# A change to a kernel

A Trainium2 kernel in raw Bass. Each change is traced through the code before it is run; then its result is given, and at the end why.

## The inputs

From the reference program:

~~~python
D_MODEL = 1024
BATCH = 1
SEQ = 512
DEPTH = 1
GRID_W = 64
CTX_LEN = 256
RET_HEADS = 4
RET_DK = D_MODEL // RET_HEADS
RET_DV = 2 * D_MODEL // RET_HEADS
RET_CHUNK = 128
DIFF_DH = 64
DIFF_HEADS = D_MODEL // (2 * DIFF_DH)
DIFF_DV = 2 * DIFF_DH
Q_BLOCK = 128
N_EXPERTS = 32
TOP_K = 4
D_FF = D_MODEL
SWIGLU_LIMIT = 7.0
SWIGLU_ALPHA = 1.702
MOE_BLOCK = 128
ROPE_BASE = 10000.0
EPS = 1e-6
RET_QK_W = RET_HEADS * RET_DK
RET_V_W = RET_HEADS * RET_DV
DIFF_QK_W = DIFF_HEADS * 2 * DIFF_DH
DIFF_V_W = DIFF_HEADS * DIFF_DV
IN_SPLITS = (RET_QK_W, RET_QK_W, RET_V_W, RET_V_W, DIFF_QK_W, DIFF_QK_W, DIFF_V_W, D_MODEL, D_MODEL)
IN_COLS = sum(IN_SPLITS)
kernel_name = "hybrid_retention_diffattn_moe_dit_block"
_drawn_inputs = setup_inputs
def setup_inputs(seed: int = 0) -> dict:
    key = jax.random.key(seed)
    ks = jax.random.split(key, 32)
    f32 = jnp.float32
    nrm = lambda k, shape, s: jax.random.normal(k, shape, f32) * s
    decay_base = jnp.asarray(np.log(2.0 ** (5 + np.arange(RET_HEADS)) - 1.0), f32)
    return {
        "x": nrm(ks[0], (BATCH, SEQ, D_MODEL), 1.0),
        "c": nrm(ks[1], (BATCH, D_MODEL), 1.0),
        "ctx": nrm(ks[2], (BATCH, CTX_LEN, D_MODEL), 1.0),
        "c_ctx": nrm(ks[3], (D_MODEL,), 1.0),
        "norm1_g": 1.0 + nrm(ks[4], (DEPTH, D_MODEL), 0.1),
        "norm2_g": 1.0 + nrm(ks[5], (DEPTH, D_MODEL), 0.1),
        "w_mod": nrm(ks[6], (DEPTH, D_MODEL, 6 * D_MODEL), 0.5 * D_MODEL ** -0.5),
        "b_mod": nrm(ks[7], (DEPTH, 6 * D_MODEL), 0.02),
        "w_in": nrm(ks[8], (DEPTH, D_MODEL, IN_COLS), D_MODEL ** -0.5),
        "ret_decay_logit": decay_base[None, None, :] + nrm(ks[9], (DEPTH, 2, RET_HEADS), 0.1),
        "ret_norm_g": 1.0 + nrm(ks[10], (DEPTH, RET_HEADS, RET_DV), 0.1),
        "diff_q_norm_g": 1.0 + nrm(ks[11], (DEPTH, DIFF_DH), 0.1),
        "diff_k_norm_g": 1.0 + nrm(ks[12], (DEPTH, DIFF_DH), 0.1),
        "diff_lambda": nrm(ks[13], (DEPTH, 4, DIFF_DH), 0.1),
        "diff_norm_g": 1.0 + nrm(ks[14], (DEPTH, DIFF_DV), 0.1),
        "w_br_ret": nrm(ks[15], (DEPTH, RET_V_W, D_MODEL), RET_V_W ** -0.5),
        "w_br_diff": nrm(ks[16], (DEPTH, DIFF_V_W, D_MODEL), DIFF_V_W ** -0.5),
        "w_out": nrm(ks[17], (DEPTH, D_MODEL, D_MODEL), D_MODEL ** -0.5),
        "router_w": nrm(ks[18], (DEPTH, D_MODEL, N_EXPERTS), D_MODEL ** -0.5),
        "router_b": nrm(ks[19], (DEPTH, N_EXPERTS), 0.01),
        "exp_w1": nrm(ks[20], (DEPTH, N_EXPERTS, D_MODEL, 2 * D_FF), D_MODEL ** -0.5),
        "exp_b1": nrm(ks[21], (DEPTH, N_EXPERTS, 2 * D_FF), 0.02),
        "exp_w2": nrm(ks[22], (DEPTH, N_EXPERTS, D_FF, D_MODEL), D_FF ** -0.5),
        "exp_b2": nrm(ks[23], (DEPTH, N_EXPERTS, D_MODEL), 0.02),
    }
def setup_inputs(seed=0):
    import zlib
    import numpy as np
    out = dict(_drawn_inputs(seed))
    spreads = {}
    factors = {'ret_norm_g': 3.147,
     'diff_q_norm_g': 5.822,
     'diff_k_norm_g': 6.012,
     'diff_lambda': 8.0,
     'diff_norm_g': 2.776,
     'router_b': 4.099,
     'exp_b1': 8.0,
     'exp_b2': 8.0}
    for name, (base, spread) in spreads.items():
        noise = np.random.default_rng([zlib.crc32(name.encode()), seed]).standard_normal(out[name].shape)
        drawn = base * np.exp(spread * noise) if base else spread * noise
        out[name] = __import__('jax').numpy.asarray(drawn.astype(out[name].dtype))
    for name, factor in factors.items():
        out[name] = (out[name] * factor).astype(out[name].dtype)
    return out
~~~

## The kernel

This version passes the check below. Parts that the changes do not touch are left out, as marked.

~~~python
import math
from contextlib import ExitStack
import concourse.bass as bass
from concourse import mybir
F32 = mybir.dt.float32
F32R = mybir.dt.float32r
BF16 = mybir.dt.bfloat16
I32 = mybir.dt.int32
U32 = mybir.dt.uint32
ALU = mybir.AluOpType
ACT = mybir.ActivationFunctionType
AX = mybir.AxisListType
P = 128
D = 1024
KC = D // P
L = 512
LT = L // P
# ... lines 18 to 21 left out
COL = 512
KH = 4
NRAW = 2
RSLOTS = 4
NSPL = 2
ERAW = 6
ESPL = 4
AHEAD = 2
# ... lines 30 to 37 left out
N_EXPERTS = 32
TOP_K = 4
# ... lines 40 to 44 left out
MAX_BLOCKS = L * TOP_K // P - 1 + N_EXPERTS
OVER = MAX_BLOCKS - N_EXPERTS
ITEMS = MAX_BLOCKS + 2
# ... lines 48 to 63 left out
FIRST = 8
C_ID = 0
C_TRI = C_ID + P
# ... lines 67 to 70 left out
C_IOTA = C_ROPE_D + LT * 2 * DH
C_TOK = C_IOTA + N_EXPERTS
C_THR = C_TOK + LT
C_CODE = C_THR + 1
C_EXP = C_CODE + 1
C_EYE3 = C_EXP + 1
N_CONST = C_EYE3 + N_EXPERTS
# ... lines 78 to 86 left out
A_XN = 4096
A_GFB, A_GAB, A_A2B, A_SH2B = 8192, 9216, 10240, 11264
# ... lines 89 to 91 left out
A_GAP = 13312
A_RT = 15872
A_EW = 10240
A_PICK, A_SLOTS = 14336, 15360
A_XG, A_Y, A_GS, A_TH, A_AC = 0, 1024, 2048, 3072, 9216
# ... lines 97 to 109 left out
V_SEQ = ((3, 4, 5, 0, 1, 2), (3, 4, 5, 0, 1, 2))
DONE_HEADS = 8 * RET_HEADS
DONE_Q, DONE_K, DONE_V = ((DONE_HEADS + a, DONE_HEADS + b) for a, b in ((0, 13), (3, 16), (8, 21)))
DONE_OUT = DONE_HEADS + 26
# ... lines 114 to 125 left out
    first = (j if isinstance(i, int) and i == 0 else j - (MOE_N - FIRST)) % ERAW
    before = (first < MOD_SLOTS) + (first + MOD_SLOTS < MOD_N) + (first in OUT_RAW[::3])
# ... lines 128 to 134 left out
class Steps:
    def __init__(self, eng, sem, base=0):
        self.eng, self.sem, self.base, self.k = eng, sem, base, 0
    def did(self, ins):
        ins.then_inc(self.sem, 1)
        self.k += 1
    def wait(self):
        self.eng.wait_ge(self.sem, self.base + self.k)
# ... lines 143 to 151 left out
def build(nc, a, scratch):
    mod_d, h2_d, list_d, acc_d, accr_d = scratch
    ctx = ExitStack()
    with ctx:
        def sb(name, shape, dt=F32):
            return ctx.enter_context(nc.sbuf_tensor(name, shape, dt))
        def sem(name):
            return ctx.enter_context(nc.semaphore(name))
        cst = sb("cst", [P, N_CONST])
# ... lines 161 to 170 left out
        ones = sb("ones", [P, 16])
        ss = sb("ss", [P, 16])
        sm = sb("sm", [P, 16])
        rs = sb("rs", [P, 16])
# ... lines 175 to 186 left out
        small = sb("small", [P, 32])
        def F(off, *shape):
            n = 1
            for s in shape:
                n *= s
            v = ar[:, off:off + n]
            if len(shape) == 1:
                return v
            names = "abc"[:len(shape)]
            return v.rearrange("p (%s) -> p %s" % (" ".join(names), " ".join(names)),
                               **{names[k]: shape[k] for k in range(len(shape) - 1)})
        ps = ctx.enter_context(nc.psum_tensor("ps", [P, 8, 512], F32))
        psf = ps[:, :, :].rearrange("p b n -> p (b n)")
        ident = cst[:, C_ID:C_ID + P]
# ... lines 201 to 290 left out
        tile_done = sem("tile_done")
        vec2 = sem("vec2")
        rw_loaded = sem("rw_loaded")
        xn_done = sem("xn_done")
        tail = sem("tail")
        n2_sq = sem("n2_sq")
        n2_rstd = sem("n2_rstd")
        pool_t = sem("pool_t")
        n2_done = sem("n2_done")
# ... lines 300 to 303 left out
        m_ready = sem("m_ready")
        pick_ready = sem("pick_ready")
        first_ready = sem("first_ready")
        pos_done = sem("pos_done")
# ... lines 308 to 310 left out
        route_ready = sem("route_ready")
        route_step = sem("route_step")
        flag_ready = sem("flag_ready")
        items_ready = sem("items_ready")
        listed = sem("listed")
# ... lines 316 to 319 left out
        gathered = sem("gathered")
        xt_turned = sem("xt_turned")
        xt_hi = sem("xt_hi")
        xt_lo = sem("xt_lo")
        sel_ready = sem("sel_ready")
        sel_used = sem("sel_used")
        cur_ready = sem("cur_ready")
        b2_loaded = sem("b2_loaded")
        dense_ready = sem("dense_ready")
        gb_hi = sem("gb_hi")
# ... lines 330 to 336 stand in the diff
        act_turned = sem("act_turned")
# ... lines 338 to 341 left out
        b2_scaled = sem("b2_scaled")
# ... lines 343 to 347 left out
        stored = sem("stored")
# ... lines 349 to 364 left out
        items_i = sb("items_i", [1, 2 * ITEMS], I32)
        count_i = sb("count_i", [1, 2], I32)
        cur = sb("cur", [P, 2], I32)
# ... lines 368 to 374 left out
        def R(*shape):
            n = 1
            for x in shape:
                n *= x
            rt[0] += n
            assert rt[0] <= A_WORDS
            return F(rt[0] - n, *shape)
# ... lines 382 to 384 left out
        topv = R(LT, 8)
        topf = R(LT, 8)
        gate = R(LT, TOP_K)
# ... lines 388 to 394 stand in the diff
        lval = R(LT * TOP_K, 2).bitcast(I32)
        listsb = R(4 * N_EXPERTS, 2).bitcast(I32)
        allone = R(P)
        dense = R(LT, 2 + N_EXPERTS)
        slots1 = F(A_SLOTS, P)
        slots_i = F(A_SLOTS + P, P).bitcast(I32)
        earlier = F(A_SLOTS + 2 * P, LT, N_EXPERTS)
        place1 = F(A_SLOTS + 3 * P, LT, 2)
        first = F(A_SLOTS + 3 * P + 2 * LT, 2, 2)
        pad = F(A_SLOTS + 3 * P + 2 * LT + 4, 4)
        pick = F(A_PICK, LT, 2, P)
# ... lines 406 to 413 stand in the diff
        def out_columns(w, k, kq):
# ... lines 415 to 419 left out
        def _(sp):
# ... lines 421 to 530 left out
            def load_w1(e, i, j):
                if isinstance(i, int) and i == 0 and j < RSLOTS:
                    sp.wait_ge(hi_made, OUT0 - RET0 + OUT_RAW.index(j) + 1)
                    sp.wait_ge(lo_made, OUT0 - RET0 + OUT_RAW.index(j) + 1)
                elif not isinstance(i, int) or j >= ERAW:
                    sp.wait_ge(e_lo, chunk(i, j) - ERAW + 1)
                sp.dma_start(e_raw[raw_slot(i, j)], a["exp_w1"][one(e), j * P:(j + 1) * P, :].rearrange(
                    "o p n -> p (o n)")).then_inc(e_loaded[raw_slot(i, j)], 16)
            def load_w2(e, i, j, k):
                sp.wait_ge(e_lo, chunk(i, j) - ERAW + 1)
# ... lines 541 to 543 left out
            for j in range(RSLOTS - 1):
                load_w1(0, 0, j)
# ... lines 546 to 561 stand in the diff
                for j in range(FIRST):
                    load_w1(i, i, j)
                for k in range(MOE_N - FIRST):
                    load_w2(i - 1, i, FIRST + k, k)
            sp.wait_ge(items_ready, 1)
            n_items = sp.value_load(count_i[0:1, 0:1], min_val=N_EXPERTS, max_val=MAX_BLOCKS)
# ... lines 568 to 582 left out
        def _(pool):
# ... lines 584 to 610 left out
            def hold():
                pool.sem_inc(pool_tick, 1)
            def rstd(src, n, mean, st, out=None, m0=0):
                hold()
                st.did(pool.tensor_scalar(sm[:, m0:m0 + n], src, 1.0 / mean, EPS, ALU.mult, ALU.add))
                st.wait()
                return pool.tensor_tensor(out=rs[:, 0:n] if out is None else out, in0=sm[:, m0:m0 + n],
                                          in1=half[:, 0:n], op=ALU.pow)
# ... lines 619 to 631 left out
            with pool.Fori(0, GROUPS) as g:
# ... lines 633 to 640 left out
                for t in range(LT):
                    pool.wait_ge(ob_sum, at(g, LT, t + 1))
                    rstd(ss[:, 8:12], HG, 2 * DH, Steps(pool, pool_d, at(g, PD, LT + TT + t)),
                         out=rs[:, 8:12]).then_inc(ob_rstd, 1)
# ... lines 645 to 650 left out
            pool.iota(slots_i, [[1, P]], base=1, channel_multiplier=0).then_inc(ones_made, 1)
            pool.memset(low_rows[:, :], 0.0).then_inc(ones_made, 1)
            for n, r in enumerate((32, 96)):
# ... lines 654 to 662 stand in the diff
                for n in range(t * TOP_K, (t + 1) * TOP_K):
                    pool.indirect_dma_start(list_d, bass.IndirectOffsetOnAxis(ap=lrow[:, n:n + 1], axis=0),
                                            lval[:, n, :], None).then_inc(listed, 16)
            def gather(rows):
                pool.indirect_dma_start(F(A_XG, D), None, h2_d,
                                        bass.IndirectOffsetOnAxis(ap=rows, axis=0),
                                        bounds_check=L - 1, oob_is_err=False).then_inc(gathered, 16)
            firsti = first[:, :, :].bitcast(I32)
            for t in range(LT - 1):
                row_rstd(t)
            list_tile(0)
# ... lines 674 to 688 stand in the diff
            pool.wait_ge(items_ready, 1)
            pool.wait_ge(list_back, 16)
            n_items = pool.value_load(count_i[0:1, 0:1], min_val=N_EXPERTS, max_val=MAX_BLOCKS)
            def next_sel(i, e1):
                pool.wait_ge(sel_used, i + 1)
                hold()
# ... lines 695 to 701 stand in the diff
                pool.wait_ge(pool_m, i + 1)
                hold()
                gather(nxt[:, 0:1])
            def scatter(i):
                pool.wait_ge(y_out, i + 1)
                hold()
                pool.indirect_dma_start(a["out"], bass.IndirectOffsetOnAxis(ap=cur[:, 0:1], axis=0),
                                        F(A_Y, D), None, bounds_check=L - 1, oob_is_err=False,
                                        compute_op=ALU.add).then_inc(y_added, 16)
                pool.wait_ge(y_added, i * 16)
                hold()
            def item(i):
                code = pool.value_load(items_i[0:1, bass.ds(i, 1)], min_val=0, max_val=4 * N_EXPERTS - 1)
                e1 = pool.value_load(items_i[0:1, bass.ds(i + ITEMS + 1, 1)], min_val=0, max_val=N_EXPERTS - 1)
                code2 = pool.value_load(items_i[0:1, bass.ds(i + 2, 1)], min_val=0, max_val=4 * N_EXPERTS - 1)
                next_sel(i, e1)
                next_gather(i, code2)
                scatter(i)
# ... lines 720 to 734 stand in the diff
            pool.wait_ge(cur_ready, n_items)
            hold()
            for c in range(2):
# ... lines 738 to 744 stand in the diff
                pool.wait_ge(half_out, c + 1)
                hold()
                pool.indirect_dma_start(halves, bass.IndirectOffsetOnAxis(ap=half_rows[:, c:c + 1], axis=0),
                                        F(A_Y, D)[:, c * COL:(c + 1) * COL], None, bounds_check=2 * L - 1,
                                        oob_is_err=False, compute_op=ALU.add).then_inc(last_added, 16)
        @block.scalar
        def _(act):
# ... lines 752 to 996 left out
            def row_squares(t):
                act.wait_ge(xn_done, 2 * t + 2)
                if t:
# ... lines 1000 to 1005 stand in the diff
                               accum_out=gsum[:, t, 0:1]).then_inc(g_exp, 1)
            def x_columns(t, q):
# ... lines 1008 to 1011 left out
                act.activation(F(A_H2T, 2, KC, P)[:, t % 2, 4 * q:4 * q + 4, :],
# ... lines 1013 to 1019 stand in the diff
                act.wait_ge(e_loaded[s], rounds(i, j) * 16 + 16)
                act.activation(e_whi[j % ESPL], e_raw[s], ACT.Copy).then_inc(e_hi, 1)
            xthi = yhi[:, 0:2, :].rearrange("p a (k n) -> p (a k) n", n=P)
            acthi = ylo[:, 0:2, :].rearrange("p a (k n) -> p (a k) n", n=P)
            def x_high(n):
                for q in range(2):
                    act.wait_ge(xt_turned, n * 2 + q + 1)
                    act.activation(xthi[:, 4 * q:4 * q + 4, :], ps[:, q, :].rearrange("p (c n) -> p c n", c=4),
                                   ACT.Copy).then_inc(xt_hi, 1)
            def glu(i):
                act.wait_ge(e_used, chunk(i, FIRST - 1) + 1)
                act.activation(F(A_GS, D), psf[:, 2 * COL:4 * COL], ACT.Silu, scale=ALPHA).then_inc(glu_done, 1)
            def act_high(i):
                for hf in range(2):
                    act.wait_ge(act_turned, i * 2 + hf + 1)
                    act.activation(acthi[:, 4 * hf:4 * hf + 4, :], ps[:, act_bank(i, hf), :].rearrange("p (c n) -> p c n", c=4),
                                   ACT.Copy, scale=1.0 / ALPHA).then_inc(act_hi, 1)
            def item(i):
# ... lines 1038 to 1055 left out
            x_columns(1, 1)
            row_squares(2)
# ... lines 1058 to 1107 stand in the diff
            act.wait_ge(items_ready, 1)
            n_items = act.value_load(count_i[0:1, 0:1], min_val=N_EXPERTS, max_val=MAX_BLOCKS)
            extra_blocks(act, n_items, item)
# ... lines 1111 to 1115 left out
        def _(dve):
# ... lines 1117 to 1538 left out
            def scale_rows(t, c0=0, c1=2):
                cols = slice(c0 * COL, c1 * COL)
                dve.wait_ge(xn_done, 2 * t + c1)
                tl.did(V.tensor_tensor(ht[t][:, cols], xn[:, t, cols], F(A_A2B, D)[:, cols], ALU.mult))
# ... lines 1543 to 1556 left out
            iota = cst[:, C_IOTA:C_IOTA + N_EXPERTS]
            def choose(t):
# ... lines 1559 to 1568 left out
                V.tensor_scalar(topv[:, t, 4:8], topv[:, t, 0:4], topv[:, t, 0:1], None, ALU.subtract).then_inc(g_arg, 1)
                tl.wait()
                tl.did(V.tensor_tensor(of_tile(onehot, t), iota.unsqueeze(1).broadcast_to((P, TOP_K, N_EXPERTS)),
# ... lines 1572 to 1586 stand in the diff
                n0, n1 = t * TOP_K, (t + 1) * TOP_K
# ... lines 1588 to 1597 left out
                V.tensor_reduce(dense[:, t, 2:2 + N_EXPERTS], prod.rearrange("p k e -> p e k"), AX.X,
                                ALU.add).then_inc(dense_ready, 1)
# ... lines 1600 to 1606 stand in the diff
                ins.then_inc(pick_ready, 1)
            def place(t):
                n0, n1 = t * TOP_K, (t + 1) * TOP_K
                dve.wait_ge(dense_ready, t + 1)
                tl.did(V.tensor_tensor(prod, of_tile(onehot, t),
                                       ps[:, 2 * t, 64:96].unsqueeze(1).broadcast_to((P, TOP_K, N_EXPERTS)), ALU.mult))
                tl.wait()
                tl.did(V.tensor_reduce(slot[:, n0:n1], prod, AX.X, ALU.add))
                tl.wait()
                V.scalar_tensor_tensor(out=lrow[:, n0:n1], in0=slot[:, n0:n1], scalar=float(N_EXPERTS),
                                       in1=topf[:, t, 0:TOP_K], op0=ALU.mult, op1=ALU.add).then_inc(route_ready, 1)
            def lo_e(i, j):
                s = raw_slot(i, j)
                dve.wait_ge(e_hi, chunk(i, j) + 1)
                dve.wait_ge(e_loaded[s], rounds(i, j) * 16 + 16)
                V.tensor_tensor(e_wlo[j % ESPL], e_raw[s], e_whi[j % ESPL].bitcast(F32),
                                ALU.subtract).then_inc(e_lo, 1)
# ... lines 1624 to 1649 left out
            place(0)
# ... lines 1651 to 1698 stand in the diff
            actlo = ylo[:, 2:4, :].rearrange("p a (k n) -> p (a k) n", n=P)
            def x_low(n):
                for q in range(2):
                    dve.wait_ge(xt_hi, n * 2 + q + 1)
                    V.tensor_tensor(xtlo[:, 4 * q:4 * q + 4, :], ps[:, q, :].rearrange("p (c n) -> p c n", c=4),
                                    xthi[:, 4 * q:4 * q + 4, :].bitcast(F32), ALU.subtract).then_inc(xt_lo, 1)
            gs, ac = F(A_GS, D), F(A_AC, D)
            def activate(i, between):
                dve.wait_ge(e_used, chunk(i, FIRST - 1) + 1)
                V.tensor_scalar(ac, psf[:, 4 * COL:6 * COL], 1.0 - LIMIT, 1.0 + LIMIT, ALU.max,
                                ALU.min).then_inc(moe_step, 1)
                between()
                dve.wait_ge(glu_done, i + 1)
                dve.wait_ge(moe_step, i + 1)
                V.scalar_tensor_tensor(out=ac, in0=gs, scalar=GLU_TOP, in1=ac, op0=ALU.min,
                                       op1=ALU.mult).then_inc(act_done, 1)
# ... lines 1715 to 1727 left out
            def item(i):
# ... lines 1729 to 1733 left out
                for j in range(ESPL, MOE_N - 1):
                    lo_e(i, j)
                activate(i, lambda: lo_e(i, MOE_N - 1))
                x_low(i + 1)
# ... lines 1738 to 1764 stand in the diff
            dve.wait_ge(items_ready, 1)
            n_items = dve.value_load(count_i[0:1, 0:1], min_val=N_EXPERTS, max_val=MAX_BLOCKS)
# ... lines 1767 to 1772 left out
            dve.wait_ge(cur_ready, end + 1)
# ... lines 1774 to 1779 left out
        def _(pe):
            def mm(out, lhsT, rhs, start, stop, skip=False):
                return pe.matmul(out, lhsT, rhs, start=start, stop=stop, skip_group_check=skip)
# ... lines 1783 to 2144 left out
            def logits(t, q):
                pe.wait_ge(h2_out, 2 * t + q + 1)
                for k in range(4 * q, 4 * q + 4):
                    last = mm(ps[:, 2 * t, 0:N_EXPERTS], F(A_H2T, 2, KC, P)[:, t % 2, k, :], rw[:, k, :],
                              k == 0, k == KC - 1)
# ... lines 2150 to 2167 stand in the diff
            for t in range(2):
                for c in range(2):
# ... lines 2170 to 2191 left out
            turn_rows(2, 1)
            out_part(3, 1, 0)
# ... lines 2194 to 2220 stand in the diff
            actlo = ylo[:, 2:4, :].rearrange("p a (k n) -> p (a k) n", n=P)
            def turn_x():
                for q in range(2):
                    for c in range(4):
                        k = 4 * q + c
                        last = pe.transpose(ps[:, q, c * P:(c + 1) * P], F(A_XG, D)[:, k * P:(k + 1) * P], ident)
# ... lines 2227 to 2236 stand in the diff
                                            F(A_AC, 2, COL)[:, hf, c * P:(c + 1) * P], ident)
                    last.then_inc(act_turned, 1)
# ... lines 2239 to 2245 stand in the diff
                        last = mm(ps[:, 2 + b, :], sel[r, :], bias[b % 2][r], not late, False)
                    last.then_inc(sel_used, 1)
                if not late:
                    add_bias()
                for kk in range(KC):
                    if kk:
                        pe.wait_ge(e_lo, chunk(i, kk) + 1)
                    if late and kk == KH:
                        pe.wait_ge(xt_lo, 2)
# ... lines 2255 to 2266 left out
            def down(i, at_i, j0):
                pe.wait_ge(act_lo, i * 2 + 2)
                pe.wait_ge(y_out, i + 1)
                for k in range(MOE_N - FIRST):
                    j = j0 + k
                    pe.wait_ge(e_lo, chunk(at_i, j) + 1)
                    for q in range(2):
                        kk = 2 * k + q
                        for c in range(2):
                            o = ps[:, 6 + c, :]
                            cols = slice(q * D + c * COL, q * D + (c + 1) * COL)
                            wh, wl = e_whi[j % ESPL][:, cols], e_wlo[j % ESPL][:, cols]
                            mm(o, acthi[:, kk, :], wh, kk == 0, False)
# ... lines 2280 to 2304 stand in the diff
                    pe.wait_ge(gb_out, 2 * t)
                else:
                    pe.wait_ge(gb_lo, 2)
# ... lines 2308 to 2319 stand in the diff
            end = pe.value_load(count_i[0:1, 1:2], min_val=N_EXPERTS - 1, max_val=MAX_BLOCKS - 1)
# ... lines 2321 to 2398 left out
~~~

## The check

Each version is built for the chip and then run in the instruction-level simulator with its race detector on. The run must end, and the outputs must be finite and agree with the reference within bounds. A version can fail by a data race, a semaphore race, a deadlock, NaN or inf, wrong values, a read of memory that it has not written, or a refusal by the build. The simulator fills memory that was never written with NaN and refuses most reads of bytes that still belong to an earlier tile.

## Change 1, to the kernel above

~~~diff
--- before.py
+++ after.py
@@ -330,7 +330,7 @@
         gb_lo = sem("gb_lo")
         gb_done = sem("gb_done")
         gb_out = sem("gb_out")
-        acc_init = sem("acc_init")
+        out_summed = sem("out_summed")
         glu_done = sem("glu_done")
         act_done = sem("act_done")
         moe_step = sem("moe_step")
@@ -388,7 +388,8 @@
         gsum = R(LT, 2)
         logit = R(LT, N_EXPERTS)
         onehot = R(LT * TOP_K, N_EXPERTS)
-        mask3 = R(LT, 3 * N_EXPERTS)
+        mask = R(LT, N_EXPERTS)
+        mask_sums = R(3, N_EXPERTS)
         slot = R(LT * TOP_K)
         junk32 = R(N_EXPERTS)
         lrow = R(LT * TOP_K).bitcast(I32)
@@ -406,8 +407,8 @@
         prod = F(A_SLOTS + P, TOP_K, N_EXPERTS)
         ht = [F(A_HT, 2, D)[:, 0, :], F(A_HT, 2, D)[:, 1, :]] + [
             raw[:, RSLOTS - 1, :, :].rearrange("p k n -> p (k n)")[:, k * D:(k + 1) * D] for k in range(2)]
-        b2 = F(A_GAB, D)[0:N_EXPERTS, :]
-        bias_rows = [F(A_TH, D), F(A_GAP + D, D), F(A_XN, D), F(A_XN + D, D)]
+        b2 = F(A_GAB, D)[0:3 * N_EXPERTS, :]
+        bias_rows = [F(A_TH, D), F(A_PICK, D)]
         dense3 = ylo[0:96, 0, :]
         b23 = ylo[0:96, 2:4, :].rearrange("p a n -> p (a n)")
         block = ctx.enter_context(nc.Block())
@@ -546,16 +547,16 @@
             for t in range(LT):
                 if t == LT - 1:
                     sp.wait_ge(xn_done, 2 * LT)
-                    sp.dma_start(b2, a["exp_b2"]).then_inc(b2_loaded, 16)
+                    for r in range(3):
+                        sp.dma_start(b2[r * N_EXPERTS:(r + 1) * N_EXPERTS, :], a["exp_b2"]).then_inc(b2_loaded, 16)
                 sp.wait_ge(n2_done, t + 1)
                 sp.dma_start(h2_d[t * P:(t + 1) * P, :], ht[t]).then_inc(h2_stored, 16)
+            load_w1(0, 0, RSLOTS)
             sp.wait_ge(h2_stored, 16 * LT)
-            sp.wait_ge(first_ready, 1)
-            sp.wait_ge(gathered, 16)
-            for j in range(RSLOTS - 1, ERAW):
-                load_w1(0, 0, j)
-            for t in range(LT):
-                sp.dma_start(a["out"][t * P:(t + 1) * P, :], F(A_XN, LT, D)[:, t, :]).then_inc(stored, 16)
+            sp.wait_ge(pos_done, LT)
+            load_w1(0, 0, RSLOTS + 1)
+            sp.wait_ge(xt_turned, 2)
+            load_w1(0, 0, RSLOTS - 1)
             for j in range(ERAW, FIRST):
                 load_w1(0, 0, j)
             with sp.Fori(1, N_EXPERTS) as i:
@@ -654,9 +655,14 @@
                 pool.wait_ge(ones_made, 3 + n)
                 pool.memset(low_rows[r:r + 32, :], -1.0).then_inc(ones_made, 1)
             pool.wait_ge(ones_made, 5)
+            tail_sum = Steps(pool, pool_t, LT - 1)
             def row_rstd(t):
-                pool.wait_ge(n2_sq, t + 1)
-                rstd(ss[:, t:t + 1], 1, D, Steps(pool, pool_t, t), out=rs[:, t:t + 1], m0=t).then_inc(n2_rstd, 1)
+                pool.wait_ge(n2_sq, t + 1 + t // (LT - 1))
+                if t == LT - 1:
+                    hold()
+                    tail_sum.did(pool.tensor_tensor(out=ss[:, t:t + 1], in0=ss[:, LT:LT + 1], in1=ss[:, LT + 1:LT + 2], op=ALU.add))
+                    tail_sum.wait()
+                rstd(ss[:, t:t + 1], 1, D, Steps(pool, pool_t, t + t // (LT - 1)), out=rs[:, t:t + 1], m0=t).then_inc(n2_rstd, 1)
             eye3 = cst[:, C_EYE3:C_EYE3 + N_EXPERTS]
             def list_tile(t):
                 pool.wait_ge(route_ready, t + 1)
@@ -674,15 +680,20 @@
             row_rstd(LT - 1)
             pool.tensor_copy(sel, eye3[:, 0:1].broadcast_to((P, P))).then_inc(sel_ready, 1)
             list_tile(1)
+            pool.wait_ge(b2_loaded, 48)
+            pool.wait_ge(vec2, 80)
+            hold()
+            pool.tensor_tensor(out=b2, in0=b2, in1=F(A_GFB, D)[0:3 * N_EXPERTS, :], op=ALU.mult).then_inc(b2_scaled, 1)
+            list_tile(2)
             pool.wait_ge(first_ready, 1)
             pool.wait_ge(h2_stored, 16 * LT)
-            gather(firsti[:, 0, 0:1])
-            list_tile(2)
+            hold()
+            gather(firsti[:, 1, 0:1])
+            pool.tensor_copy(cur[:, :], firsti[:, 0, :]).then_inc(cur_ready, 1)
+            pool.wait_ge(gb_hi, 1)
+            hold()
+            pool.tensor_tensor(out=b23[32:64, :], in0=b2[32:64, :], in1=b23[32:64, :].bitcast(F32), op=ALU.subtract).then_inc(gb_lo, 1)
             list_tile(3)
-            pool.tensor_copy(cur[:, :], firsti[:, 0, :]).then_inc(cur_ready, 1)
-            pool.wait_ge(xt_turned, 2)
-            pool.wait_ge(gathered, 16)
-            gather(firsti[:, 1, 0:1])
             pool.wait_ge(listed, 16 * LT * TOP_K)
             pool.dma_start(listsb[:, :, :].rearrange("p (b e) w -> p b (e w)", b=4),
                            list_d.rearrange("(b p e) w -> p b (e w)", p=P, e=N_EXPERTS)).then_inc(list_back, 16)
@@ -695,7 +706,7 @@
                 pool.tensor_copy(sel, cst[:, bass.ds(e1 + C_EYE3, 1)].broadcast_to((P, P))).then_inc(sel_ready, 1)
             def next_gather(i, code2):
                 pool.wait_ge(xt_turned, i * 2 + 4)
-                pool.wait_ge(gathered, i * 16 + 32)
+                pool.wait_ge(gathered, i * 16 + 16)
                 hold()
                 pool.tensor_copy(nxt[:, :], listsb[:, bass.ds(code2, 1), :].rearrange(
                     "p o w -> p (o w)")).then_inc(pool_m, 1)
@@ -720,15 +731,16 @@
                 pool.tensor_copy(cur[:, :], listsb[:, bass.ds(code, 1), :].rearrange(
                     "p o w -> p (o w)")).then_inc(cur_ready, 1)
             next_sel(0, 1)
-            pool.wait_ge(stored, 16 * LT)
             for t in range(LT):
+                if t == LT - 1:
+                    next_gather(0, 2)
                 pool.wait_ge(gb_out, 2 * t + 2)
                 hold()
-                pool.indirect_dma_start(a["out"], bass.IndirectOffsetOnAxis(ap=lval[:, t * TOP_K, 0:1], axis=0),
-                                        bias_rows[t], None, bounds_check=L - 1, oob_is_err=False,
-                                        compute_op=ALU.add).then_inc(acc_init, 16)
-            next_gather(0, 2)
-            pool.wait_ge(acc_init, 16 * LT)
+                xn = F(A_XN, LT, D)[:, t, :]
+                pool.tensor_tensor(out=xn, in0=xn, in1=bias_rows[t % 2], op=ALU.add).then_inc(out_summed, 1)
+                pool.wait_ge(out_summed, t + 1)
+                pool.dma_start(a["out"][t * P:(t + 1) * P, :], xn).then_inc(stored, 16)
+            pool.wait_ge(stored, 16 * LT)
             with pool.Fori(1, N_EXPERTS) as i:
                 item(i)
             extra_blocks(pool, n_items, item)
@@ -738,7 +750,7 @@
                 pool.tensor_scalar(half_rows[:, c:c + 1], cur[:, 0:1], 2.0, float(c), ALU.mult, ALU.add).then_inc(pool_m, 1)
             pool.wait_ge(pool_m, n_items + 2)
             hold()
-            pool.wait_ge(gathered, n_items * 16 + 32)
+            pool.wait_ge(gathered, n_items * 16 + 16)
             hold()
             halves = a["out"].rearrange("t (c n) -> (t c) n", c=2)
             for c in range(2):
@@ -1000,6 +1012,11 @@
                     act.wait_ge(n2_sq, t)
                 act.activation(F(A_TH, D), F(A_XN, LT, D)[:, t, :], ACT.Square,
                                accum_out=ss[:, t:t + 1]).then_inc(n2_sq, 1)
+            def half_squares(c):
+                act.wait_ge(xn_done, 2 * LT - 1 + c)
+                act.wait_ge(n2_sq, LT - 1 + c)
+                act.activation(F(A_TH, 2, COL)[:, c, :], F(A_XN, LT, D)[:, LT - 1, c * COL:(c + 1) * COL], ACT.Square,
+                               accum_out=ss[:, LT + c:LT + c + 1]).then_inc(n2_sq, 1)
             def gate_exp(t):
                 act.wait_ge(g_arg, t + 1)
                 act.activation(gate[:, t, :], topv[:, t, 4:8], ACT.Exp,
@@ -1013,7 +1030,7 @@
                                ps[:, n, :].rearrange("p (c n) -> p c n", c=4), ACT.Copy).then_inc(h2_out, 1)
             def hi_e(i, j):
                 if isinstance(i, int) and i == 0 and j < ESPL:
-                    act.wait_ge(tile_done, DONE_OUT + 2 * LT)
+                    act.wait_ge(tile_done, DONE_OUT + 2 * LT - (j < NSPL))
                 else:
                     act.wait_ge(e_used, chunk(i, j) - ESPL + 1)
                 s = raw_slot(i, j)
@@ -1058,50 +1075,49 @@
             gate_exp(1)
             x_columns(2, 0)
             x_columns(2, 1)
+            half_squares(0)
+            hi_e(0, 0)
             gate_exp(2)
             x_columns(3, 0)
-            row_squares(3)
+            hi_e(0, 1)
+            half_squares(1)
             x_columns(3, 1)
+            hi_e(0, 2)
             gate_exp(3)
-            hi_e(0, 0)
-            hi_e(0, 1)
             act.wait_ge(b_loaded, 64)
             bsrc = F(A_BSRC, D)
             act.activation(bsrc[64:128, :], bsrc[64:128, :], ACT.Identity, bias=ones[64:128, 0:1]).then_inc(bias_hi, 1)
             act.wait_ge(bias_hi, 1)
             for q in range(2):
                 act.activation(bias[q], bsrc[:, q * COL:(q + 1) * COL], ACT.Copy).then_inc(bias_hi, 1)
-            hi_e(0, 2)
-            hi_e(0, 3)
             x_high(0)
             act.wait_ge(b2_scaled, 1)
-            act.activation(b23[0:32, :], b2, ACT.Copy).then_inc(gb_hi, 1)
-            act.activation(b23[64:96, :], b2, ACT.Copy).then_inc(gb_hi, 1)
+            act.activation(b23, b2, ACT.Copy).then_inc(gb_hi, 1)
+            hi_e(0, 3)
+            hi_e(0, 4)
             act.wait_ge(route_step, 5)
             act.activation(dense3[0:32, :], ps[0:N_EXPERTS, 7, :], ACT.Copy).then_inc(gb_hi, 1)
             act.activation(dense3[32:64, :], ps[0:N_EXPERTS, 7, :], ACT.Copy).then_inc(gb_hi, 1)
             def bias_out(t):
-                if t == 2:
-                    act.wait_ge(stored, 16 * LT)
                 act.wait_ge(gb_done, t + 1)
                 if t == 0:
-                    act.wait_ge(n2_sq, LT)
+                    act.wait_ge(n2_sq, LT + 1)
+                if t >= 2:
+                    act.wait_ge(out_summed, t - 1)
                 for c in range(2):
-                    act.activation(bias_rows[t][:, c * COL:(c + 1) * COL], ps[:, 6 + c, :],
+                    act.activation(bias_rows[t % 2][:, c * COL:(c + 1) * COL], ps[:, 6 + c, :],
                                    ACT.Copy).then_inc(gb_out, 1)
-            for j in range(ESPL, FIRST - 1):
+            for j in range(ESPL + 1, FIRST):
                 hi_e(0, j)
             bias_out(0)
-            hi_e(0, FIRST - 1)
-            for t in range(1, LT):
-                bias_out(t)
-                if t < LT - 1:
-                    hi_e(1, t - 1)
+            hi_e(1, 0)
+            bias_out(1)
+            hi_e(1, 1)
+            x_high(1)
             act.activation(junk32[:, 0:1], ones[:, 0:1], ACT.Silu)
             glu(0)
-            x_high(1)
-            for j in range(LT - 2, AHEAD):
-                hi_e(1, j)
+            bias_out(2)
+            bias_out(3)
             item(1)
             with act.Fori(2, N_EXPERTS) as i:
                 item(i)
@@ -1572,15 +1588,16 @@
                                        topf[:, t, 0:TOP_K].unsqueeze(2).broadcast_to((P, TOP_K, N_EXPERTS)),
                                        ALU.is_equal))
                 tl.wait()
-                V.tensor_reduce(mask3[:, t, 0:32], of_tile(onehot, t).rearrange("p k e -> p e k"), AX.X,
+                V.tensor_reduce(mask[:, t, :], of_tile(onehot, t).rearrange("p k e -> p e k"), AX.X,
                                 ALU.add).then_inc(m_ready, 1)
-                dve.wait_ge(m_ready, 2 * t + 1)
+                dve.wait_ge(m_ready, t + 1)
                 if t == 0:
-                    tl.did(V.tensor_copy(earlier[:, 1, :], mask3[:, 0, 0:32]))
+                    tl.did(V.tensor_copy(earlier[:, 1, :], mask[:, 0, :]))
                 elif t < LT - 1:
-                    tl.did(V.tensor_tensor(earlier[:, t + 1, :], earlier[:, t, :], mask3[:, t, 0:32], ALU.add))
-                tl.did(V.tensor_copy(mask3[:, t, 32:64], mask3[:, t, 0:32]))
-                V.tensor_copy(mask3[:, t, 64:96], mask3[:, t, 0:32]).then_inc(m_ready, 1)
+                    tl.did(V.tensor_tensor(earlier[:, t + 1, :], earlier[:, t, :], mask[:, t, :], ALU.add))
+                else:
+                    V.tensor_tensor(mask_sums, earlier[:, t, :].unsqueeze(1).broadcast_to((P, 3, N_EXPERTS)),
+                                    mask[:, t, :].unsqueeze(1).broadcast_to((P, 3, N_EXPERTS)), ALU.add).then_inc(m_ready, 1)
             lvf = lval[:, :, :].bitcast(F32)
             of_tile = lambda v, t: v[:, t * TOP_K:(t + 1) * TOP_K, :]
             def gates_of(t):
@@ -1600,7 +1617,7 @@
             def pick_rows(t):
                 dve.wait_ge(pos_done, t + 1)
                 tl.did(V.scalar_tensor_tensor(out=place1[:, t, :], in0=ps[:, 2 * t, 64:66], scalar=1.0,
-                                              in1=mask3[:, t, 0:2], op0=ALU.add, op1=ALU.mult))
+                                              in1=mask[:, t, 0:2], op0=ALU.add, op1=ALU.mult))
                 tl.wait()
                 for e in range(2):
                     ins = V.tensor_scalar(pick[:, t, e, :], slots1, place1[:, t, e:e + 1], None, ALU.is_equal)
@@ -1651,48 +1668,17 @@
             pick_rows(1)
             place(1)
             shift_rows(2)
+            scale_rows(3, 0, 1)
             choose(2)
             gates_of(2)
-            scale_rows(3, 0, 1)
             new_x(1, 3)
             scale_rows(3, 1, 2)
             pick_rows(2)
+            place(2)
+            choose(3)
             shift_rows(3)
-            choose(3)
-            gates_of(3)
             pick_rows(3)
-            dve.wait_ge(route_step, 1)
-            firsti = first[:, :, :].bitcast(I32)
-            tl.did(V.tensor_scalar(pad[:, 2:4], ps[:, 1, 0:8:4], pad[:, 1:2], pad[:, 0:1], ALU.mult, ALU.add))
-            tl.did(V.tensor_copy(first[:, 0, 1:2], ps[:, 1, 2:3]))
-            tl.did(V.tensor_copy(first[:, 1, 1:2], ps[:, 1, 7:8]))
-            tl.wait()
-            V.tensor_tensor(firsti[:, :, 0:1], pad[:, 2:4].unsqueeze(2), ps[:, 1, 1:8:4].unsqueeze(2),
-                            ALU.add).then_inc(first_ready, 1)
-            place(2)
-            place(3)
             lo_e(0, 0)
-            dve.wait_ge(route_step, 2)
-            V.tensor_scalar(small[0:96, 0:1], ps[0:96, 3, 0:1], cst[0:96, C_THR:C_THR + 1], None,
-                            ALU.is_gt).then_inc(flag_ready, 1)
-            dve.wait_ge(route_step, 3)
-            tl.did(V.tensor_copy(small[0:96, 1:2], ps[0:96, 3, 0:1]))
-            tl.wait()
-            dve.wait_ge(flag_ready, 1)
-            V.tensor_scalar(small[0:96, 8:8 + OVER + 2], iota[0:96, 0:OVER + 2], small[0:96, 1:2], small[0:96, 0:1],
-                            ALU.is_equal, ALU.mult).then_inc(flag_ready, 1)
-            dve.wait_ge(route_step, 4)
-            for q in range(2):
-                tl.did(V.tensor_copy(items_i[0:1, q * ITEMS:q * ITEMS + N_EXPERTS], iota[0:1, :]))
-                tl.did(V.tensor_copy(items_i[0:1, q * ITEMS + N_EXPERTS:(q + 1) * ITEMS],
-                                     ps[0:1, 3, q * (OVER + 2):(q + 1) * (OVER + 2)]))
-            tl.did(V.tensor_scalar(count_i[0:1, 1:2], ps[0:1, 3, 2 * (OVER + 2):2 * (OVER + 2) + 1], float(N_EXPERTS - 1),
-                                   None, ALU.add))
-            V.tensor_scalar(count_i[0:1, 0:1], ps[0:1, 3, 2 * (OVER + 2):2 * (OVER + 2) + 1], float(N_EXPERTS), None,
-                            ALU.add).then_inc(items_ready, 1)
-            dve.wait_ge(b2_loaded, 16)
-            dve.wait_ge(vec2, 80)
-            V.tensor_tensor(b2, b2, F(A_GFB, D)[0:N_EXPERTS, :], ALU.mult).then_inc(b2_scaled, 1)
             xthi = yhi[:, 0:2, :].rearrange("p a (k n) -> p (a k) n", n=P)
             xtlo = yhi[:, 2:4, :].rearrange("p a (k n) -> p (a k) n", n=P)
             acthi = ylo[:, 0:2, :].rearrange("p a (k n) -> p (a k) n", n=P)
@@ -1738,27 +1724,52 @@
                 for j in range(AHEAD):
                     lo_e(i + 1, j)
             x_low(0)
-            for j in range(1, KH):
-                lo_e(0, j)
+            lo_e(0, 1)
+            gates_of(3)
+            place(3)
+            dve.wait_ge(route_step, 1)
+            V.tensor_scalar(small[0:96, 0:1], ps[0:96, 0, 0:1], cst[0:96, C_THR:C_THR + 1], None,
+                            ALU.is_gt).then_inc(flag_ready, 1)
+            lo_e(0, 2)
+            dve.wait_ge(route_step, 2)
+            firsti = first[:, :, :].bitcast(I32)
+            tl.did(V.tensor_scalar(pad[:, 2:4], ps[:, 1, 0:8:4], pad[:, 1:2], pad[:, 0:1], ALU.mult, ALU.add))
+            tl.did(V.tensor_copy(first[:, 0, 1:2], ps[:, 1, 2:3]))
+            tl.did(V.tensor_copy(first[:, 1, 1:2], ps[:, 1, 7:8]))
+            tl.wait()
+            V.tensor_tensor(firsti[:, :, 0:1], pad[:, 2:4].unsqueeze(2), ps[:, 1, 1:8:4].unsqueeze(2),
+                            ALU.add).then_inc(first_ready, 1)
+            dve.wait_ge(route_step, 3)
+            tl.did(V.tensor_copy(small[0:96, 1:2], ps[0:96, 0, 0:1]))
+            tl.wait()
+            dve.wait_ge(flag_ready, 1)
+            V.tensor_scalar(small[0:96, 8:8 + OVER + 2], iota[0:96, 0:OVER + 2], small[0:96, 1:2], small[0:96, 0:1],
+                            ALU.is_equal, ALU.mult).then_inc(flag_ready, 1)
+            lo_e(0, 3)
             dve.wait_ge(ones_made, 5)
             dve.wait_ge(bias_hi, 3)
             for q in range(2):
                 V.scalar_tensor_tensor(out=bias[q], in0=bias[q].bitcast(F32), scalar=low_rows[:, 0:1],
                                        in1=F(A_BSRC, D)[:, q * COL:(q + 1) * COL], op0=ALU.mult,
                                        op1=ALU.add).then_inc(bias_lo, 1)
-            dve.wait_ge(gb_hi, 2)
-            V.tensor_tensor(b23[32:64, :], b2, b23[0:32, :].bitcast(F32), ALU.subtract).then_inc(gb_lo, 1)
-            dve.wait_ge(gb_hi, 4)
+            dve.wait_ge(route_step, 4)
+            for q in range(2):
+                tl.did(V.tensor_copy(items_i[0:1, q * ITEMS:q * ITEMS + N_EXPERTS], iota[0:1, :]))
+                tl.did(V.tensor_copy(items_i[0:1, q * ITEMS + N_EXPERTS:(q + 1) * ITEMS],
+                                     ps[0:1, 0, q * (OVER + 2):(q + 1) * (OVER + 2)]))
+            tl.did(V.tensor_scalar(count_i[0:1, 1:2], ps[0:1, 0, 2 * (OVER + 2):2 * (OVER + 2) + 1], float(N_EXPERTS - 1),
+                                   None, ALU.add))
+            V.tensor_scalar(count_i[0:1, 0:1], ps[0:1, 0, 2 * (OVER + 2):2 * (OVER + 2) + 1], float(N_EXPERTS), None,
+                            ALU.add).then_inc(items_ready, 1)
+            lo_e(0, 4)
+            dve.wait_ge(gb_hi, 3)
             V.tensor_tensor(dense3[64:96, :], ps[0:N_EXPERTS, 7, :], dense3[0:32, :].bitcast(F32),
                             ALU.subtract).then_inc(gb_lo, 1)
-            for j in range(KH, FIRST):
+            for j in range(KH + 1, FIRST):
                 lo_e(0, j)
-            for j in range(LT - 2):
-                lo_e(1, j)
-            activate(0, lambda: None)
+            lo_e(1, 0)
             x_low(1)
-            for j in range(LT - 2, AHEAD):
-                lo_e(1, j)
+            activate(0, lambda: lo_e(1, 1))
             item(1)
             with dve.Fori(2, N_EXPERTS) as i:
                 item(i)
@@ -2150,18 +2161,27 @@
                 if q:
                     last.then_inc(lg_done, 1)
             def places(t):
-                pe.wait_ge(m_ready, 2 * t + 1)
+                pe.wait_ge(m_ready, t + 1)
                 o = ps[:, 2 * t, 64:64 + N_EXPERTS]
                 if t:
                     mm(o, allone, earlier[:, t, :], True, False)
-                mm(o, tri, mask3[:, t, 0:32], t == 0, True).then_inc(pos_done, 1)
+                mm(o, tri, mask[:, t, :], t == 0, True).then_inc(pos_done, 1)
             def first_rows(t):
-                pe.wait_ge(pick_ready, t + 1)
+                pe.wait_ge(dense_ready, t + 1)
                 for e in range(2):
                     last = mm(ps[:, 1, 4 * e:4 * e + 4], pick[:, t, e, :], dense[:, t, 0:4], t == 0 and e == 0,
                               t == LT - 1 and e == 1, True)
                 if t == LT - 1:
                     last.then_inc(route_step, 1)
+            def direct_rows(t, q):
+                pe.wait_ge(pick_ready, t + 1)
+                pe.wait_ge(n2_done, t + 1)
+                for c in range(4):
+                    k = 4 * q + c
+                    last = mm(ps[:, q, c * P:(c + 1) * P], ht[t][:, k * P:(k + 1) * P], pick[:, t, 0, :],
+                              t == 0 and c == 0, t == LT - 1 and c == 3, True)
+                if t == LT - 1:
+                    last.then_inc(xt_turned, 1)
             for t in range(2):
                 for c in (1, 0):
                     out_part(t, c, 0)
@@ -2194,27 +2214,41 @@
             logits(2, 0)
             logits(2, 1)
             turn_rows(3, 0)
-            first_rows(0)
             out_part(3, 1, 1)
-            first_rows(1)
             logits(3, 0)
             places(2)
             turn_rows(3, 1)
+            pe.wait_ge(route_ready, 1)
+            direct_rows(0, 0)
             logits(3, 1)
-            first_rows(2)
+            direct_rows(0, 1)
+            direct_rows(1, 0)
+            direct_rows(1, 1)
             places(3)
-            first_rows(3)
-            pe.wait_ge(m_ready, 2 * LT)
-            for t in range(LT):
-                last = mm(ps[0:96, 3, 0:1], mask3[:, t, :], ones[:, 0:1], t == 0, t == LT - 1)
-            last.then_inc(route_step, 1)
-            pe.wait_ge(flag_ready, 1)
-            mm(ps[0:96, 3, 0:1], tri[0:96, 0:96], small[0:96, 0:1], True, True).then_inc(route_step, 1)
-            pe.wait_ge(flag_ready, 2)
-            oh = small[0:96, 8:8 + OVER + 2]
-            mm(ps[0:1, 3, 0:OVER + 2], cst[0:96, C_CODE:C_CODE + 1], oh, True, True)
-            mm(ps[0:1, 3, OVER + 2:2 * OVER + 4], cst[0:96, C_EXP:C_EXP + 1], oh, True, True)
-            mm(ps[0:1, 3, 2 * OVER + 4:2 * OVER + 5], small[0:96, 0:1], ones[0:96, 0:1], True, True).then_inc(route_step, 1)
+            for t in range(2, LT):
+                for q in range(2):
+                    direct_rows(t, q)
+            def route(kk):
+                if kk == 0:
+                    pe.wait_ge(xt_lo, 2)
+                    pe.wait_ge(m_ready, LT + 1)
+                    mm(ps[0:96, 0, 0:1], mask_sums.rearrange("p r e -> p (r e)"), ones[:, 0:1], True, True).then_inc(route_step, 1)
+                    for t in range(LT - 1):
+                        first_rows(t)
+                elif kk == 1:
+                    first_rows(LT - 1)
+                    pe.wait_ge(flag_ready, 1)
+                    mm(ps[0:96, 0, 0:1], tri[0:96, 0:96], small[0:96, 0:1], True, True).then_inc(route_step, 1)
+                elif kk == 2:
+                    pe.wait_ge(flag_ready, 2)
+                    oh = small[0:96, 8:8 + OVER + 2]
+                    mm(ps[0:1, 0, 0:OVER + 2], cst[0:96, C_CODE:C_CODE + 1], oh, True, True)
+                    mm(ps[0:1, 0, OVER + 2:2 * OVER + 4], cst[0:96, C_EXP:C_EXP + 1], oh, True, True)
+                    mm(ps[0:1, 0, 2 * OVER + 4:2 * OVER + 5], small[0:96, 0:1], ones[0:96, 0:1], True, True).then_inc(route_step, 1)
+                    pe.wait_ge(route_ready, LT)
+                    for t in range(LT):
+                        last = pe.transpose(ps[0:N_EXPERTS, 7, t * P:(t + 1) * P], dense[:, t, 2:2 + N_EXPERTS], ident)
+                    last.then_inc(route_step, 1)
             xthi = yhi[:, 0:2, :].rearrange("p a (k n) -> p (a k) n", n=P)
             xtlo = yhi[:, 2:4, :].rearrange("p a (k n) -> p (a k) n", n=P)
             acthi = ylo[:, 0:2, :].rearrange("p a (k n) -> p (a k) n", n=P)
@@ -2227,10 +2261,11 @@
                     last.then_inc(xt_turned, 1)
             def turn_act(i):
                 pe.wait_ge(act_done, i + 1)
-                if isinstance(i, int):
+                early = isinstance(i, int) and i == 0
+                if early:
                     pe.wait_ge(gb_out, 2 * LT)
                 for hf in range(2):
-                    if not isinstance(i, int):
+                    if not early:
                         pe.wait_ge(xt_lo, i * 2 + 3 + hf)
                     for c in range(4):
                         last = pe.transpose(ps[:, act_bank(i, hf), c * P:(c + 1) * P],
@@ -2239,7 +2274,7 @@
             def up(i, between=None):
                 pe.wait_ge(sel_ready, i + 1)
                 pe.wait_ge(e_lo, chunk(i, 0) + 1)
-                late = isinstance(i, int)
+                late = isinstance(i, int) and i == 0
                 def add_bias():
                     for b in (0, 2, 1, 3):
                         r = slice(b // 2 * 64, b // 2 * 64 + 64)
@@ -2280,25 +2315,24 @@
                             mm(o, acthi[:, kk, :], wl, False, False)
                             last = mm(o, actlo[:, kk, :], wh, False, kk == KC - 1)
                     last.then_inc(e_used, 1)
-            def item(i):
-                up(i)
-                pe.wait_ge(gathered, i * 16 + 32)
+            def item(i, between=None):
+                up(i, between)
+                pe.wait_ge(gathered, i * 16 + 16)
                 pe.wait_ge(act_lo, i * 2)
                 turn_x()
                 down(i - 1, i, FIRST)
                 turn_act(i)
-            pe.wait_ge(route_ready, LT)
-            pe.wait_ge(dense_ready, LT)
-            for t in range(LT):
-                last = pe.transpose(ps[0:N_EXPERTS, 7, t * P:(t + 1) * P], dense[:, t, 2:2 + N_EXPERTS], ident)
-            last.then_inc(route_step, 1)
-            pe.wait_ge(first_ready, 1)
-            pe.wait_ge(items_ready, 1)
-            pe.wait_ge(gathered, 16)
-            turn_x()
+            pe.wait_ge(route_ready, LT - 1)
             pe.wait_ge(xt_lo, 1)
-            def bias_part(kk):
-                t = kk - 3
+            def first_block(kk):
+                if kk < 3:
+                    route(kk)
+                if kk == FIRST - 2:
+                    pe.wait_ge(items_ready, 1)
+                    pe.wait_ge(first_ready, 1)
+                    pe.wait_ge(gathered, 16)
+                    turn_x()
+                t = kk - 4
                 if not 0 <= t < LT:
                     return
                 if t:
@@ -2308,12 +2342,15 @@
                 for c in range(2):
                     last = mm(ps[:, 6 + c, :], dense3[:, t * P:(t + 1) * P], b23[:, c * COL:(c + 1) * COL], True, True)
                 last.then_inc(gb_done, 1)
-            up(0, bias_part)
-            pe.wait_ge(gathered, 32)
-            turn_x()
-            turn_act(0)
+            up(0, first_block)
+            pe.wait_ge(glu_done, 1)
+            pe.wait_ge(moe_step, 1)
             pe.wait_ge(xt_lo, 4)
-            with pe.Fori(1, N_EXPERTS) as i:
+            def first_act(kk):
+                if kk == 0:
+                    turn_act(0)
+            item(1, first_act)
+            with pe.Fori(2, N_EXPERTS) as i:
                 item(i)
             n_items = pe.value_load(count_i[0:1, 0:1], min_val=N_EXPERTS, max_val=MAX_BLOCKS)
             extra_blocks(pe, n_items, item)
~~~

### Trace

1. Hunks in order.
- Semaphore `acc_init` becomes `out_summed`.
- `mask3` becomes `mask` plus `mask_sums`. `b2` grows to 96 partitions, and `bias_rows` shrinks to two buffers, `F(A_TH, D)` and `F(A_PICK, D)`.
- SP: three `exp_b2` loads, earlier `load_w1`, and no stores of `a["out"]`.
- Pool: `row_rstd(3)` sums two halves; Pool scales `b2` and makes the low part of `b23`. The block 0 gather is dropped. `gathered` thresholds fall by 16, and `out_summed` and `stored` come from Pool.
- ACT: `half_squares`, new order of `hi_e`, one `b23` copy, `bias_out` with two buffers, `x_high(1)` before `glu(0)`.
- DVE: `choose` makes `mask_sums`; routing work moves among `lo_e(0, j)`; `x_low(1)` comes before `activate(0, ...)`.
- PE: `direct_rows` builds block 0 into banks 0 and 1, `route(kk)` uses banks 0, 1 and 7, `turn_x` for block 1 sits in `first_block`, and `turn_act(0)` moves into `item(1, ...)`.

2. `m_ready`: `choose(t)` adds one for each t, and t = 3 adds one more, total 5. `places(t)` waits t + 1 and `route(0)` waits `LT + 1` = 5. `earlier[:, 3, :]` is written at t = 2 and read with `mask[:, 3, :]` for the sums, which is the whole mask total, repeated three times for 96 columns. The count closes.

3. `n2_sq`: `row_squares(0..2)` give 3 and `half_squares` gives 4 and 5. `row_rstd(3)` waits 3 + 1 + 1 = 5. `pool_t`: `tail_sum` has base 3 and waits 4, then `Steps` has base 4 and waits 5. Closed.

4. Does `direct_rows(0, 0)` overwrite tile 0's places in bank 0? `places(0)` wrote `ps[:, 0, 64:96]`, and `place(0)` is the reader that signals `route_ready`. `pe.wait_ge(route_ready, 1)` stands before the write. `direct_rows(0, 1)` follows `logits(3, 1)`, which waits `h2_out` 8, so every column copy is done. The start flag is set only for t = 0, c = 0, which clears the bank's bits; columns c = 1..3 then overwrite, as the Trainium skill's PSUM page states for groups on disjoint columns. Bank use by the unprinted `turn_rows` cannot be traced here.

5. Does `route` reuse bank 0 too soon? `route(0)` waits `xt_lo` 2, after both x reads. `route_step` runs: 1 mask sums, 2 `first_rows(3)`, 3 `tri`, 4 codes, 5 dense transposes. DVE waits 1, 2, 3, 4 in that order, and `flag_ready` 1 and 2 guard the rewrites of bank 0. `place(3)` precedes DVE's first `route_step` wait, so `route_ready` 4 is reached. No cycle.

6. `gb_hi` and `gb_lo`: ACT gives `gb_hi` 1 with the 96-partition copy, then 2 and 3. Pool waits 1, DVE waits 3. `gb_lo` has one increment from Pool and one from DVE, and PE waits for both (2), so either order meets it. Banks 6 and 7 are written by the bias matmul only after that wait. Bank 6's old reader `place(3)` precedes DVE's `gb_lo` increment, and the bank 7 reads are those increments' own inputs. Closed.

7. `gathered`: one gather before the loop gives 16. `next_gather(0, 2)` gives 32; `item(1)` on PE waits 32. Consistent. `A_XG` is regathered only after `xt_turned` 4. Closed.

8. Bias buffers: `bias_rows[1]` covers `pick`. Its last reader is `first_rows(3)` at kk = 1; `bias_out(1)` waits `gb_done` 2, issued by PE at kk = 5, and matmuls complete in program order. `bias_out(2)` waits `out_summed` 1 before it reuses buffer 0. Closed.

9. Is there a cycle at the last bias tile? At kk = 7, t = 3, PE waits `gb_out` 6, which needs `bias_out(2)`, which ACT issues after `glu(0)`, which waits `e_used` 8. With `between(kk)` called after chunk kk's matmuls, `e_used` reaches 8 first and PE goes on. With the call before them, PE waits for ever. Lines 2255-2266, holding the call, are left out.

10. Block 1's x: `first_block` at `kk == FIRST - 2`, i.e. kk = 6, runs `turn_x()`, whose two halves bring `xt_turned` to 3 and 4. After it `up(0)` still has chunk kk = 7. Weight chunk j is rows `j * P:(j + 1) * P` of `exp_w1`, so chunk 7's stationary operands are `xthi[:, 7, :]` and `xtlo[:, 7, :]` of block 0.
Which accesses overwrite those? ACT's `x_high(1)` writes `xthi[:, 4 * q:4 * q + 4, :]`; q = 1 covers columns 4..7 and waits only `act.wait_ge(xt_turned, n * 2 + q + 1)` = 4.

11. Do ACT's earlier waits cover chunk 7? The order is `bias_out(0)`, `hi_e(1, 0)`, `bias_out(1)`, `hi_e(1, 1)`, `x_high(1)`. `bias_out(1)` waits `gb_done` 2, set at kk = 5. Block 0 has 8 chunks in `hi_e(0, 0..7)`, so `chunk(1, 1)` is 9 and `hi_e(1, 1)` waits `e_used` 9 - 4 + 1 = 6, the end of kk = 5. `xt_turned` 4 carries it to the end of kk = 6 when the call is after the matmuls. Nothing reaches `e_used` 8. The wait that does is in `glu(0)`: `act.wait_ge(e_used, chunk(i, FIRST - 1) + 1)`. The old ACT order was `glu(0)` and then `x_high(1)`, and the old PE called `turn_x()` after `up(0, bias_part)` returned. Both protections are gone.

12. The same holds for `xtlo`: DVE runs `lo_e(1, 0)`, then `x_low(1)`, then `activate(0, ...)`. `x_low(1)` waits `xt_hi` 3 and 4; `lo_e(1, 0)` waits `e_hi` 9, which ACT reached from `e_used` 5. The `e_used` 8 wait stands in `activate`, after `x_low(1)`. So the write of `xtlo[:, 4:8, :]` is not ordered after chunk 7's reads either. `lo_e(0, 7)` having run only shows that chunk 7's weights are ready.

13. Could an unprinted line of `up` close this? Nothing in ACT's or DVE's printed path waits on anything later than `turn_x`, and the engines are ordered only by semaphores. PE would have to finish chunk 7's matmuls before `first_block(6)`, which its loop `for kk in range(KC)` with a per-chunk `e_lo` wait does not suggest. PE issues chunk 7 right after `turn_x` and tile 2's bias, while ACT is waiting for `xt_turned` and DVE for `xt_hi`, so a real overlap is likely too.

14. Ranking: the unordered rewrite of `xthi[:, 7, :]` and `xtlo[:, 7, :]` while chunk 7 of block 0 may read them is shown by the printed waits. The cycle of step 9 depends on an unseen call position and is less likely. Space and the other counts show nothing. The forecast is a data race between PE's reads in `up(0)` and ACT's `x_high(1)`, with DVE's `x_low(1)` as a second pair.

Verdict before the run: it fails with a data race (chance of passing: 10 in 100).

### Result

The version failed with a data race.

~~~text
RaceCondition: Serialization hazard (Pool instruction with Q7 core 2 reading SBUF partitions 32-47 then Pool instruction with Q7 core 0 reading SBUF partitions 32-47): the earlier instruction completes at semaphore $222 >= 192 and engine Pool has only waited for $222 >= 0 when the current instruction issues; two Q7 cores both reading, or both writing, the same 16 SBUF partitions at the same time can corrupt data and hang the Pool engine (seen on trn2 hardware). Make the Pool engine wait for the earlier instruction's completion before it issues the current one.
Earlier instruction:
I-1101 :  PL DMACopy out=[dt.int32@list_d_set:[[2, 16384], [1, 2]]] in=[dt.int32@ar_set+17230:[[17920, 128], [1, 2]], dt.int32@ar_set+17203:[[17920, 128], [1, 1]], R[Pool_last_index_1099]] queue=qPoolDynamic mode=Copy oob_is_err=True cce_op=AluOpType.bypass single_packet=False ant_dge_precooked=False  update:S[listed]+=16
Current instruction:
I-1111 :  PL TensorTensor out=[dt.float32r@ylo_set+66560:[[2048, 32], [1, 1024]]] in=[dt.float32@ar_set+582656:[[17920, 32], [1, 1024]], dt.float32@ylo_set+66560:[[2048, 32], [1, 1024]]] op=AluOpType.subtract  update:S[gb_lo]++1
~~~

## Trying a fix

I-1101 completes at 192 on `listed`: three tiles times four scatters times 16, so it is the last scatter of `list_tile(2)`, and core 2 reads its partitions 32-47. I-1111 is Pool's new subtraction into `b23[32:64, :]`. Its operands start at partition 32, so core 0 serves 32-47, and Pool has not waited on `listed`. The change set this off by moving the subtraction from DVE to Pool. Waits would have to cover the scatters, the gather and the `cur` copy before it, and `list_tile(3)` after it. Starting at partition 0 removes the mismatch against all of them. `b2` holds three copies, and `dense3` holds high, high, low, so low, high, high in `b23` gives the same three products. Separately, steps 10 to 12 find `x_high(1)` unordered after chunk 7's reads; that needs an `e_used` wait of 8.

~~~diff
--- before.py
+++ after.py
@@ -693,5 +693,5 @@
             pool.wait_ge(gb_hi, 1)
             hold()
-            pool.tensor_tensor(out=b23[32:64, :], in0=b2[32:64, :], in1=b23[32:64, :].bitcast(F32), op=ALU.subtract).then_inc(gb_lo, 1)
+            pool.tensor_tensor(out=b23[0:32, :], in0=b2[0:32, :], in1=b23[0:32, :].bitcast(F32), op=ALU.subtract).then_inc(gb_lo, 1)
             list_tile(3)
             pool.wait_ge(listed, 16 * LT * TOP_K)
@@ -1114,4 +1114,5 @@
             bias_out(1)
             hi_e(1, 1)
+            act.wait_ge(e_used, FIRST)
             x_high(1)
             act.activation(junk32[:, 0:1], ones[:, 0:1], ACT.Silu)
~~~

The subtraction now has core 0 on partitions 0-15 and core 1 on 16-31, as its neighbours do, and the bias product keeps its three terms. The `e_used` wait also orders `x_low(1)` through `xt_hi`. It closes no cycle if `between` is called after a chunk's matmuls, since PE then needs only `bias_out(1)` before chunk 7. Step 9's call position and reused regions behind left-out lines may still hide a second fault in so large a change. Chance of passing: 62 in 100.

The patched version passed the check.

The patched version passes, so the Pool hazard is gone and no deadlock or wrong value came in; it was not run on a chip. The `b23` hunk cures the fault and keeps the work on Pool. No run tested the `e_used` wait alone. The race it closes rests on the left-out body of `up`, so it may be more order than needed. It gives up any overlap of `x_high(1)` and `x_low(1)` with chunk 7.

## Why change 1 failed

The rule is the message's: two Q7 cores must not both read, or both write, the same 16 partitions at once, and cores are counted from an operand's start partition. `hold()` is an increment and not a wait, and Pool's first wait on `listed` stands after `list_tile(3)`. Before the change DVE did this subtraction, so no second Pool core was involved. The hazard is real on trn2.

The trace in hindsight. Failure was forecast, but from a wrong cause. Step 14 forecast a race "between PE's reads in `up(0)` and ACT's `x_high(1)`"; the message names two Pool instructions. Step 6 noted that "Pool waits 1" on `gb_hi` and closed, without setting the start partition 32 against the scatters in flight.

The pair of steps 10 to 12 is likely a second fault, but no run reported it, and the patched version waits for it. Those steps and 13 rest on the left-out body of `up`. Step 9's cycle did not show: the patched version keeps `bias_out(2)` after `glu(0)` and ends. Step 4 left `turn_rows` open; the passing run reports nothing there.

To carry over. When work moves to Pool, note each operand's start partition and count Q7 cores from it; if it differs from that of a Pool instruction that may still be in flight, and both read or both write the same partitions through different cores, look for a wait that orders the later one after the earlier one's completion, or start both at the same partition.
